# A change to a kernel

A Trainium2 kernel in Tile. Each change is traced through the code before it is run; then its result is given, and at the end why.

## The inputs

From the reference program:

~~~python
D_MODEL = 1024
BATCH = 1
SEQ = 256
DEPTH = 1
CONV_DIM = D_MODEL
CONV_WIDTH = 31
GMLP_DIM = D_MODEL
GMLP_HEADS = 8
GMLP_HEAD_DIM = GMLP_DIM // GMLP_HEADS
CHUNK = 128
N_EXPERTS = 32
TOP_K = 4
D_EXPERT = D_MODEL
SWIGLU_ALPHA = 1.702
SWIGLU_LIMIT = 7.0
MOE_BLOCK = 256
LN_EPS = 1e-5
DEEPNORM_ALPHA = (2.0 * DEPTH) ** 0.25
DEEPNORM_BETA = (8.0 * DEPTH) ** -0.25
N_MOD = 6
IN_WIDTHS = (CONV_DIM, CONV_DIM, GMLP_DIM, GMLP_DIM, D_MODEL, D_MODEL)
IN_DIM = sum(IN_WIDTHS)
IN_SPLITS = tuple(int(s) for s in np.cumsum(IN_WIDTHS)[:-1])
kernel_name = "conformer_gmlp_moe_deepnorm_block"
_first_inputs = setup_inputs
_narrow_inputs = setup_inputs
~~~

The reference program's inputs, by name, type and shape:

~~~text
x: float32 [1, 256, 1024]
c: float32 [1, 1024]
w_ada: float32 [1, 1024, 6144]
b_ada: float32 [1, 6144]
w_in: float32 [1, 1024, 6144]
b_in: float32 [1, 6144]
conv_w: float32 [1, 31, 1024]
conv_b: float32 [1, 1024]
ln_a_g: float32 [1, 1024]
ln_a_b: float32 [1, 1024]
w_pa: float32 [1, 1024, 1024]
b_pa: float32 [1, 1024]
ln_v_g: float32 [1, 1024]
ln_v_b: float32 [1, 1024]
w_s: float32 [1, 8, 128, 128]
b_s: float32 [1, 8, 128]
w_pb: float32 [1, 1024, 1024]
b_pb: float32 [1, 1024]
w_out: float32 [1, 1024, 1024]
b_out: float32 [1, 1024]
post1_g: float32 [1, 1024]
post1_b: float32 [1, 1024]
w_router: float32 [1, 1024, 32]
b_router: float32 [1, 32]
w_up: float32 [1, 32, 1024, 2048]
b_up: float32 [1, 32, 2048]
w_down: float32 [1, 32, 1024, 1024]
b_down: float32 [1, 32, 1024]
post2_g: float32 [1, 1024]
post2_b: float32 [1, 1024]
~~~

## The kernel

This version passes the check below. Parts that the changes do not touch are left out, as marked.

~~~python
from contextlib import ExitStack
import concourse.bass as bass
import concourse.tile as tile
from concourse import mybir
from concourse._compat import with_exitstack
F32 = mybir.dt.float32
F32R = mybir.dt.float32r
BF16 = mybir.dt.bfloat16
I32 = mybir.dt.int32
U32 = mybir.dt.uint32
AF = mybir.ActivationFunctionType
ALU = mybir.AluOpType
AX = mybir.AxisListType
ET = mybir.EngineType
PSUM = bass.MemoryType.PSUM
P = 128
D = 1024
T = 256
KC = D // P
NE = 32
# ... lines 21 to 26 left out
NRAW = 4
# ... lines 28 to 33 left out
def tile_decoder_block(ctx: ExitStack, tc: tile.TileContext,
                       x, c, w_ada, b_ada, w_in, b_in, conv_w, conv_b, ln_a_g, ln_a_b, w_pa, b_pa,
                       ln_v_g, ln_v_b, w_s, b_s, w_pb, b_pb, w_out, b_out, post1_g, post1_b,
                       w_router, b_router, w_up, b_up, w_down, b_down, post2_g, post2_b, out):
    nc = tc.nc
    V, S, G, PE = nc.vector, nc.scalar, nc.gpsimd, nc.tensor
    cst = ctx.enter_context(tc.tile_pool(name="cst", bufs=1))
    wp = ctx.enter_context(tc.tile_pool(name="wp", bufs=UNITS))
# ... lines 42 to 46 left out
    ctx.enter_context(tc.manual_schedule(engines={ET.PE, ET.SP}))
    in_order = tc.manual_schedule(engines={ET.Activation, ET.DVE, ET.Pool})
    in_order.__enter__()
    def dbg(name, ap):
        if DBG is not None:
            DBG(nc, name, ap)
    def unit(name, dtype=F32):
        return wp.tile([P, 2048], dtype, tag="w", name=name)
    def unit_kt(name, dtype=F32):
        return unit(name, dtype).rearrange("p (k t) -> p k t", k=KC)
    def unit_jd(name, dtype=F32):
        return unit(name, dtype).rearrange("p (j d) -> p j d", j=2)
    def kt(t):
        return t.rearrange("p (k t) -> p k t", k=KC)
    def jd(t):
        return t.rearrange("p (j d) -> p j d", j=2)
    def hilo(name):
        return [unit_kt(name + "h", F32R), unit_kt(name + "l", F32R)]
    def ztile(name):
        return psz.tile([P, 512], F32, tag="z", name=name)
    def ttile(name):
        return pst.tile([P, 512], F32, tag="t", name=name)
    def ytile(name):
        return psy.tile([P, 512], F32, tag="y", name=name)
    xt = unit_jd("xt")
    U_a, U_b = unit("U_a"), unit("U_b")
    U_c, U_d, U_e, U_f = unit("U_c"), unit("U_d"), unit("U_e"), unit("U_f")
    acc = unit_kt("acc")
    raws = [unit_kt(f"raw{i}") for i in range(NRAW)]
    hls = [hilo(f"hl{i}") for i in range(2)]
    hT = cT = hilo("hT")
    gT = mT = hilo("gT")
    xn, sgA, h2 = jd(U_a), kt(U_a), jd(U_a)
    sgB, h2T = kt(U_b), kt(U_b)
    vt, uT = jd(U_c), kt(U_d)
    scale2, shift2 = U_c[:, :D], U_d[:, :D]
    wT, bs = [U_e[:, i * D:(i + 1) * D].rearrange("p (h t) -> p h t", h=8) for i in range(2)]
    gate2, bdn = U_e[:, :D], U_e[:NE, D:]
    sg, sq = kt(U_f), kt(U_f)
    plan = [(w_ada, h * T) for h in range(8)]
    taken = [0, 0]
    start_raws = (raws + [acc] + [kt(u) for u in (U_b, U_c, U_d, U_e)])[:8]
    def raw_of(i):
        return start_raws[i] if i < 8 else raws[i % NRAW]
    released = set()
    def fetch():
        while taken[1] < len(plan):
            i = taken[1]
            last = i - NRAW if i >= 8 + NRAW else i % NRAW if i > 7 else None
            if last is not None and last not in released:
                return
            w, col0 = plan[i]
            nc.sync.dma_start(raw_of(i), w[0].rearrange("(k p) n -> p k n", p=P)[:, :, col0:col0 + T])
            taken[1] += 1
    def take(w, col0):
        i = taken[0]
        assert i < taken[1] and plan[i][1] == col0 and plan[i][0].tensor.name == w.tensor.name, (i, col0)
        taken[0] += 1
        return i
    def release(i):
        released.add(i)
        fetch()
    rows = pp1.tile([P, 4, P], F32, name="rows")
    V.memset(rows, 0.0)
# ... lines 111 to 113 left out
    crow = pp1.tile([KC, P], F32, name="crow")
# ... lines 115 to 126 left out
    def bcast_row(src, name):
        t = pp1.tile([P, D], F32, tag="bc", name=name, bufs=3)
        nc.sync.dma_start(t, src.to_broadcast([P, D]))
        return t
    zp = pp1.tile([P, KC * (T + TAPS - 1)], F32, name="zp")
    ws_raw = zp[:, :D].rearrange("p (h s) -> p h s", h=8)
    zpv = zp.rearrange("p (k t) -> p k t", k=KC)
    yo = [zp[:, i * 512:(i + 1) * 512] for i in range(2)]
    rsw = zp[:, 1024:1024 + T]
    gate1 = pp1.tile([P, D], F32, name="gate1")
    ident = cst.tile([P, P], F32, name="ident")
    G.memset(ident, 0.0)
    G.affine_select(out=ident, in_=ident, compare_op=ALU.not_equal, fill=1.0, base=0,
                    pattern=[[-1, P]], channel_multiplier=1)
# ... lines 141 to 146 left out
    G.iota(iota, pattern=[[1, P]], base=0, channel_multiplier=0, allow_small_or_imprecise_dtypes=True)
    iotap = cst.tile([P, 1], F32, name="iotap")
    G.iota(iotap, pattern=[[0, 1]], base=0, channel_multiplier=1, allow_small_or_imprecise_dtypes=True)
    iotaq = cst.tile([P, 4], F32, name="iotaq")
    G.iota(iotaq, pattern=[[-1, 4]], base=0, channel_multiplier=1, allow_small_or_imprecise_dtypes=True)
    fg, bg, pg, late = [], [], [], []
    def run_late():
        while late:
            late.pop(0)()
    def work(n, p=0):
        for i in range(n):
            for q in (fg, bg, fg, pg):
                if q:
                    q.pop(0)()
        for _ in range(min(4 if p < 48 else 0, len(fg))):
            fg.pop(0)()
    def rsqrt_ops(y, v, t, scale=1.0):
        yi = y.bitcast(I32)
        ops = [lambda: V.tensor_scalar(v, v, scale, EPS, op0=ALU.mult, op1=ALU.add),
               lambda: V.tensor_scalar(yi, v.bitcast(I32), 1, None, op0=ALU.logical_shift_right),
               lambda: V.tensor_scalar(yi, yi, -1, 0x5F3759DF, op0=ALU.mult, op1=ALU.add)]
        for _ in range(3):
            if v.shape[-1] == 1:
                ops += [lambda: V.scalar_tensor_tensor(t, y, v, y, op0=ALU.mult, op1=ALU.mult)]
            else:
                ops += [lambda: V.tensor_tensor(t, y, y, ALU.mult), lambda: V.tensor_tensor(t, t, v, ALU.mult)]
            ops += [lambda: V.tensor_scalar(t, t, -0.5, 1.5, op0=ALU.mult, op1=ALU.add),
                    lambda: V.tensor_tensor(y, y, t, ALU.mult)]
# ... lines 175 to 181 left out
    def affine_ops(dst, src, g, b, name):
        ops, mu, rs = ln_ops(src, name)
        return ops + [lambda: V.scalar_tensor_tensor(dst, src, mu, g, op0=ALU.subtract, op1=ALU.mult),
                      lambda: V.scalar_tensor_tensor(dst, dst, rs, b, op0=ALU.mult, op1=ALU.add)]
# ... lines 186 to 197 left out
    def split_into(dst, k, full):
        S.activation(dst[0][:, k, :], full, AF.Copy)
        late.append(lambda: V.tensor_tensor(dst[1][:, k, :], full, dst[0][:, k, :], ALU.subtract))
    pr = cst.tile([P, 4, P], F32, name="pr")
    cond = cst.tile([P, KC], F32, name="cond")
    modc = cst.tile([P, 16], F32, name="modc")
    def mod_rows(h):
        unit_no = take(w_ada, h * T)
        w = raw_of(unit_no)
        ps = ytile(f"psmod{h}")
        for kk in range(2):
            for g in range(4):
                k = g * 2 + kk
                PE.matmul(ps[g * 32:(g + 1) * 32, :T], cond[:, k:k + 1].to_broadcast([P, 32]),
# ... lines 212 to 214 left out
        return r, lambda: S.activation(r, ps[:, :T], AF.Copy)
    def mod_col(h, r):
        tp = ttile(f"tpmod{h}")
        for q in range(2):
            PE.matmul(tp[:, q:q + 1], r[:, q * P:(q + 1) * P], gsel, start=True, stop=True)
        V.scalar_tensor_tensor(modc[:, h * 2:(h + 1) * 2], tp[:, 0:2], 1.0 if h >= 4 else 0.0,
# ... lines 221 to 230 left out
    def split_upto(n):
        while nsplit[0] <= min(n, len(parts) - 1):
# ... lines 233 to 240 left out
            S.activation(hl[0][:, :, cs], raw[:, :, cs], AF.Copy)
# ... lines 242 to 249 left out
    def mm3(ps, a, b):
        for k in range(KC):
            PE.matmul(ps, a[0][k], b[0][k], start=k == 0, stop=False)
            PE.matmul(ps, a[0][k], b[1][k], start=False, stop=False)
        for k in range(KC):
            PE.matmul(ps, a[1][k], b[0][k], start=False, stop=k == KC - 1)
    def ksl(a, lo, hi):
        return [a[:, k, lo:hi] for k in range(KC)]
# ... lines 258 to 276 left out
    def run_steps(steps):
        after = None
        for i, (p, f) in enumerate(steps):
            if p is not None:
# ... lines 281 to 283 left out
            ev = f()
            if after:
                after()
            after = ev
            if p is not None:
# ... lines 289 to 293 left out
    def conv_tap(w, k):
        i = w * KC + k
        return pr[:, 1 + i // 124, i % 124:i % 124 + 1]
    def tap(k, w):
        if w == 0:
            V.tensor_scalar(acc[:, k, :], zpv[:, k, 0:T], conv_tap(0, k), pr[:, 0, 48 + k:49 + k],
                            op0=ALU.mult, op1=ALU.add)
        else:
            V.scalar_tensor_tensor(acc[:, k, :], zpv[:, k, w:w + T], conv_tap(w, k), acc[:, k, :],
                                   op0=ALU.mult, op1=ALU.add)
    def pool_tap(k, w):
        if w == 0:
            S.activation(acc[:, k, :], zpv[:, k, 0:T], AF.Identity, scale=conv_tap(0, k), bias=pr[:, 0, 48 + k:49 + k])
        else:
            t = pp1.tile([P, T], F32, tag="ptap", name=f"pt{k}_{w}", bufs=3)
            S.activation(t, zpv[:, k, w:w + T], AF.Copy, scale=conv_tap(w, k))
            G.tensor_tensor(acc[:, k, :], acc[:, k, :], t, ALU.add)
    def emit_gate(ch, ps):
        S.activation(sg[:, ch, :], ps, AF.Sigmoid, bias=pr[:, 0, 8 + ch:9 + ch])
    def emit_val(ch, ps):
        V.scalar_tensor_tensor(zpv[:, ch, TAPS - 1:], ps, pr[:, 0, ch:ch + 1], sg[:, ch, :],
                               op0=ALU.add, op1=ALU.mult)
# ... lines 316 to 320 left out
    def emit_v(j, u, ps):
        V.tensor_tensor(vt[:, j, u * T:(u + 1) * T], ps, row_bc["bv"][:, u * T:(u + 1) * T], ALU.add)
        late.append(lambda: S.activation(vt[:, j, u * T:(u + 1) * T], vt[:, j, u * T:(u + 1) * T], AF.Gelu))
    def emit_u(ch, ps):
        S.activation(uT[:, ch, :], ps, AF.Gelu, bias=pr[:, 0, 16 + ch:17 + ch])
# ... lines 326 to 330 left out
        G.affine_select(out=ws_raw, in_=ws_raw, compare_op=ALU.is_ge, fill=0.0, base=0,
                        pattern=[[0, 8], [-1, P]], channel_multiplier=1)
    def ws_T(hh):
        tp = ttile(f"tpws{hh}")
        for q in range(4):
            transpose(tp[:, q * P:(q + 1) * P], ws_raw[:, hh * 4 + q, :])
        return lambda: S.activation(wT[:, hh * 4:(hh + 1) * 4, :], tp.rearrange("p (h t) -> p h t", h=4), AF.Copy)
    def mix(h):
        tp = ttile(f"tpmix{h}")
        for j in range(2):
            PE.matmul(tp[:, j * P:(j + 1) * P], vt[:, j, h * P:(h + 1) * P], wT[:, h, :], start=True, stop=True)
        def ev():
            gf = pp1.tile([P, T], F32, tag="chk", name=f"gf{h}", bufs=2)
            V.tensor_tensor(gf.rearrange("p (j t) -> p j t", j=2), tp[:, :T].rearrange("p (j t) -> p j t", j=2),
                            bs[:, h:h + 1, :].to_broadcast([P, 2, P]), ALU.add)
            V.tensor_tensor(gf, gf, uT[:, h, :], ALU.mult)
            split_into(gT, h, gf)
        return ev
    mods = [(dst[:, q * T:(q + 1) * T], 8 + i * 4 + q)
            for i, dst in enumerate((gate1, shift2, scale2, gate2)) for q in range(4)]
    pend = []
    def mod_a():
        dst, h = mods.pop(0)
        r, ev = mod_rows(h)
        pend.append((dst, h, r))
        return ev
    def mod_b():
        dst, h, r = pend.pop(0)
        ps = ytile(f"psbc{h}")
        PE.matmul(ps[:, :T], gsel.to_broadcast([P, P]), r, start=True, stop=False)
        for q in range(2):
            row = h * 2 + q
            PE.matmul(ps[:, q * P:(q + 1) * P], ident[:, row:row + 1].to_broadcast([P, P]), rows[:, 3, :],
                      start=False, stop=q == 1)
        return lambda: S.activation(dst, ps[:, :T], AF.Copy)
    def emit_sig(dst, col):
        return lambda ch, ps: S.activation(dst[:, ch, :], ps, AF.Sigmoid, bias=pr[:, 0, col + ch:col + ch + 1])
    def emit_pb(ch, ps):
        V.scalar_tensor_tensor(sgB[:, ch, :], ps, pr[:, 0, 80 + ch:81 + ch], sgB[:, ch, :], op0=ALU.add, op1=ALU.mult)
    def emit_pa(ch, ps):
        V.scalar_tensor_tensor(sgA[:, ch, :], ps, pr[:, 0, 72 + ch:73 + ch], sgA[:, ch, :], op0=ALU.add, op1=ALU.mult)
# ... lines 372 to 374 left out
    wr = cst.tile([P, KC, NE], F32, name="wr")
# ... lines 376 to 383 left out
    def loads_v():
        nc.sync.dma_start(br, b_router.to_broadcast([P, NE]))
        row_bc.update(bv=bcast_row(b_in[:, 3 * D:4 * D], "bv"), lvg=bcast_row(ln_v_g, "lvg"),
                      lvb=bcast_row(ln_v_b, "lvb"))
        nc.sync.dma_start(bs.rearrange("p h t -> p (h t)"), b_s.rearrange("o h t -> o (h t)").to_broadcast([P, D]))
# ... lines 389 to 391 left out
    def first_expert():
        V.tensor_scalar(tri, iota, iotap, None, op0=ALU.is_gt)
# ... lines 394 to 402 left out
        V.tensor_scalar(kbase[:, 0:1], gf0, iotap, 65536.0, op0=ALU.is_equal, op1=ALU.mult)
        V.tensor_tensor(kbase[:, 0:1], kbase[:, 0:1], iotap, ALU.subtract)
    ag = dense_cm(w_in, D, hT, emit_gate, "ag")
    av = dense_cm(w_in, 0, hT, emit_val, "av")
    vv = dense_tm(w_in, 3 * D, hT, emit_v, "v")
    uu = dense_cm(w_in, 2 * D, hT, emit_u, "u")
    gb = dense_cm(w_in, 5 * D, hT, emit_sig(sgB, 40), "gb")
    ga = dense_cm(w_in, 4 * D, hT, emit_sig(sgA, 32), "ga")
# ... lines 411 to 425 left out
    def chan_sum(src, name):
        ps = ytile(name)
# ... lines 428 to 431 left out
        return csum, lambda: S.activation(csum, ps[:, :T], AF.Copy, scale=-1.0 / D if src is acc else 1.0 / D)
    def to_rows(col, name):
        ps = ytile(name)
        for j in range(2):
            PE.matmul(ps[:, j * P:(j + 1) * P], col[:, j:j + 1].to_broadcast([P, P]), ident, start=True, stop=True)
# ... lines 437 to 441 left out
    def conv_mean1():
        sums["mean"], ev = chan_sum(acc, "psmu")
        return ev
    def conv_mean2():
        ps = ytile("psmub")
        PE.matmul(ps[:, :T], gsel.to_broadcast([P, P]), sums["mean"], start=True, stop=True)
        def ev():
            for k in range(KC):
                V.tensor_tensor(acc[:, k, :], acc[:, k, :], ps[:, :T], ALU.add)
                S.activation(sq[:, k, :], acc[:, k, :], AF.Square)
        return ev
    def conv_var0():
        sums["var"], ev = chan_sum(sq, "psvar")
        return ev
    def conv_var1():
        ps = ytile("psvarc")
        for j in range(2):
            PE.matmul(ps[:, j:j + 1], sums["var"][:, j * P:(j + 1) * P], gsel, start=True, stop=True)
        def ev():
            V.tensor_copy(cm[:, :, 0], ps[:, 0:2])
            run(rsqrt_ops(cm[:, :, 1], cm[:, :, 0], cm[:, :, 2]))
        return ev
    def conv_var2():
        ps = to_rows(cm[:, :, 1], "psvarb")
        def ev():
            S.activation(rsw, ps, AF.Copy)
            for k in range(KC):
                fg.append(lambda k=k: conv_a(k))
                if k:
                    fg.append(lambda k=k - 1: conv_b_(k))
            fg.append(lambda: conv_b_(KC - 1))
        return ev
    def conv_a(k):
        V.scalar_tensor_tensor(acc[:, k, :], acc[:, k, :], pr[:, 0, 56 + k:57 + k], rsw, op0=ALU.mult, op1=ALU.mult)
        S.activation(sq[:, k, :], acc[:, k, :], AF.Sigmoid, bias=pr[:, 0, 64 + k:65 + k])
    def conv_b_(k):
        V.scalar_tensor_tensor(acc[:, k, :], acc[:, k, :], pr[:, 0, 64 + k:65 + k], sq[:, k, :],
                               op0=ALU.add, op1=ALU.mult)
        split_into(cT, k, acc[:, k, :])
    def pre_pa():
        flush()
        bout = row_bc["bout"]
        V.tensor_tensor(bout, bout, gate1, ALU.mult)
        for j in range(2):
            fg.append(lambda j=j: V.scalar_tensor_tensor(xt[:, j, :], xt[:, j, :], ALPHA, bout,
                                                         op0=ALU.mult, op1=ALU.add))
# ... lines 488 to 496 left out
    def wo_step(j, n, u):
        if u == 0:
            wops[n] = ztile(f"wop{j}{n}")
        ps = wops[n]
        mm3(ps[:, u * T:(u + 1) * T], [ksl(a, j * P, (j + 1) * P) for a in mT],
            [ksl(a, 0, T) for a in hl_of(wo[n * 4 + u * 2])])
        def ev():
            cols = slice(n * 512, (n + 1) * 512)
            V.tensor_tensor(yo[n], ps, gate1[:, cols], ALU.mult)
            V.tensor_tensor(xt[:, j, cols], yo[n], xt[:, j, cols], ALU.add)
            if n == 0:
                wops["ln"] = affine_ops(xt[:, j, :], xt[:, j, :], row_bc["p1g"], row_bc["p1b"], f"lnp{j}")
            wops["ln"].pop(0)()
            if n:
                fg.extend(wops["ln"] + affine_ops(h2[:, j, :], xt[:, j, :], scale2, shift2, f"ln2{j}"))
        return ev if u else None
# ... lines 513 to 515 left out
    def lookahead(seq, i):
        lim = [q for q, _ in seq[i:] if q is not None][:3]
        return max(seq[i][0], min(lim[-1], seq[i][0] + (2 if seq[i][0] < 63 else 4)))
    upto, nmod = -1, 8
    for i, (p, f) in enumerate(seq):
        if f is mod_a:
            plan.append((w_ada, nmod * T))
            nmod += 1
        elif p is not None:
# ... lines 525 to 529 left out
    transpose(tpc[:, :KC], crow)
    S.activation(cond, tpc[:, :KC], AF.Sigmoid)
    V.tensor_tensor(cond, cond, tpc[:, :KC], ALU.mult)
    lnx = [ln_ops(xt[:, j, :], f"ln0{j}") for j in range(2)]
    both(lnx[0][0], lnx[1][0])
    for j in range(2):
        V.tensor_scalar(xn[:, j, :], xt[:, j, :], lnx[j][1], lnx[j][2], op0=ALU.subtract, op1=ALU.mult)
    rs_ = {}
    xps = []
    for h in range(9):
        if h < 8:
            rs_[h], ev = mod_rows(h)
            ev()
        if h == 1:
            tp = ttile("tp_rows")
            for i in range(4):
                transpose(tp[:, i * P:(i + 1) * P], rows[:, i, :])
            V.tensor_copy(pr.rearrange("p a b -> p (a b)"), tp)
            for kp in range(KC // 2):
# ... lines 549 to 556 left out
        if h > 4:
            for k in (2 * (h - 5), 2 * (h - 5) + 1):
                hf = pp1.tile([P, T], F32, tag="chk", name=f"hf{k}", bufs=2)
                V.tensor_scalar(hf, xps[k // 2][:, k % 2 * T:(k % 2 + 1) * T], modc[:, 8 + k:9 + k], modc[:, k:k + 1],
                                op0=ALU.mult, op1=ALU.add)
# ... lines 562 to 565 left out
    def reg(i, hi, engs):
        return nc.values_load(tabi[0:1, i:i + 1], min_val=0, max_val=hi, engines=engs)
    def load_expert(r):
        e = reg(r, NE - 1, [ET.SP]) if r else nc.values_load(e0i, min_val=0, max_val=NE - 1, engines=[ET.SP])
        kw = {} if r == 0 else dict(cond=nact_l > r - 1)
        tiles = []
        for h in range(2):
            for q in range(4):
                t = unit(f"u{r}{h}{q}").rearrange("p (k a n) -> p k a n", k=2, a=2)
                nc.sync.dma_start(t.rearrange("p k a n -> p (k a) n"), w_up[0][bass.ds(e, 1)].rearrange(
                    "o (p k) (a n) -> p (o k a) n", p=P, a=2)[:, q * 4:(q + 1) * 4, h * 512:(h + 1) * 512], **kw)
                tiles.append(t)
        for q in range(4):
            t = unit(f"d{r}{q}").rearrange("p (k n) -> p k n", k=2)
            nc.sync.dma_start(t, w_down[0][bass.ds(e, 1), q * T:(q + 1) * T, :].rearrange(
                "o (k p) n -> p (o k) n", p=P), **kw)
            tiles.append(t)
        return tiles
    run_steps(seq)
    flush()
    run_late()
    first = load_expert(0)
    dbg("x1", xt)
    dbg("h2", h2)
    p1.__exit__(None, None, None)
    wk = ctx.enter_context(tc.tile_pool(name="wk", bufs=1))
    zb = [ztile(f"zb{i}") for i in range(4)]
    tb = [ttile(f"tb{i}") for i in range(2)]
    yb = [ytile(f"yb{i}") for i in range(2)]
    xh, xl = hT
    aTh, aTl = gT
    (xmh, amh), (xml, aml) = [[t[:, :, i * P:(i + 1) * P] for i in range(2)] for t in gT]
    bup = wk.tile([P, 512], F32, name="bup")
    nc.gpsimd.dma_start(bup, b_up[0].rearrange("e (q n) -> (e q) n", n=512))
    nc.gpsimd.dma_start(bdn, b_down[0])
    stage = [[t.rearrange("p k t -> p (k t)")[:, i * D:(i + 1) * D] for t in hls[0]] for i in range(2)]
    def parts_ahead(srcs):
        def part(i):
            hi, lo = [t[:, i % 2 * 512:(i % 2 + 1) * 512] for t in stage[i // 2 % 2]]
            S.activation(hi, srcs[i], AF.Copy)
            V.tensor_tensor(lo, srcs[i], hi, ALU.subtract)
            return hi, lo
        done = [part(i) for i in range(3)]
        for i in range(len(srcs)):
            if i + 3 < len(srcs):
                done.append(part(i + 3))
            yield done[i]
    def up_parts(U):
        return parts_ahead([U[k // 2][:, k % 2, a, :] for k in range(KC) for a in range(2)])
    def down_parts(Dt):
        return parts_ahead([Dt[k // 2][:, k % 2, n * 512:(n + 1) * 512] for k in range(KC) for n in range(2)])
    early = up_parts(first[0:4])
    early_w = next(early)
    for j in range(2):
        js = slice(j * P, (j + 1) * P)
        for i, tp in enumerate((tb, yb)[j]):
            ks = slice(i * 4, i * 4 + 4)
            for k in range(4):
                transpose(tp[:, k * P:(k + 1) * P], h2[:, j, i * 4 + k:D:KC])
            v = tp.rearrange("p (k t) -> p k t", k=4)
            S.activation(h2T[:, ks, js], v, AF.Copy)
            S.activation(xh[:, ks, js], v, AF.Copy)
            V.tensor_tensor(xl[:, ks, js], v, xh[:, ks, js], ALU.subtract)
    logits = cst.tile([P, 2, NE], F32, name="logits")
    lgT = cst.tile([P, T], F32, name="lgT")
    m8 = cst.tile([P, 2, 8], F32, name="m8")
    i8 = cst.tile([P, 2, 8], U32, name="i8")
    i8f = cst.tile([P, 2, 4], F32, name="i8f")
    ew = cst.tile([P, 2, 4], F32, name="ew")
    es = cst.tile([P, 2, 2], F32, name="es")
    wd = cst.tile([P, 2, NE], F32, name="wd")
    oh = cst.tile([P, 4, NE], F32, name="oh")
    wdT = cst.tile([NE, T], F32, name="wdT")
    cnt = cst.tile([NE, 4], F32, name="cnt")
    mkT = cst.tile([NE, T], F32, name="mkT")
    cmp = cst.tile([NE, NE], F32, name="cmp")
    wR = cst.tile([P, 2, NE], F32, name="wR")
    trow = cst.tile([1, 4, NE], F32, name="trow")
    tabi = cst.tile([1, 40], I32, name="tabi")
    mR = cst.tile([P, 2, NE], BF16, name="mR")
    pos = cst.tile([P, 2, NE], F32, name="pos")
    sel = wk.tile([P, 4, NE], F32, name="sel")
    bupT = wk.tile([P, 16, NE], F32, name="bupT")
    def top_experts():
        for kk in range(2):
            for g in range(4):
                PE.matmul(tb[0][g * NE:(g + 1) * NE, :T], wr[:, g * 2 + kk, :], h2T[:, g * 2 + kk, :],
                          start=kk == 0, stop=kk == 1)
        S.activation(lgT, tb[0][:, :T], AF.Copy)
        for j in range(2):
            PE.matmul(tb[1][:, j * NE:(j + 1) * NE], lgT[:, j * P:(j + 1) * P], esel, start=True, stop=True)
        V.tensor_tensor(logits, tb[1][:, :2 * NE].rearrange("p (j e) -> p j e", j=2),
                        br[:, None, :].to_broadcast([P, 2, NE]), ALU.add)
        for j in range(2):
            V.max(m8[:, j, :], logits[:, j, :])
            V.max_index(i8[:, j, :], m8[:, j, :], logits[:, j, :])
            V.tensor_scalar(ew[:, j, :], m8[:, j, 0:4], m8[:, j, 0:1], None, op0=ALU.subtract)
        V.tensor_copy(i8f, i8[:, :, 0:4])
        S.activation(ew, ew, AF.Exp)
        V.tensor_reduce(es[:, :, 0], ew, axis=AX.X, op=ALU.add)
        V.reciprocal(es[:, :, 1], es[:, :, 0])
        V.tensor_tensor(ew, ew, es[:, :, 1:2].to_broadcast([P, 2, 4]), ALU.mult)
        for j in range(2):
            for q in range(4):
                V.tensor_scalar(oh[:, q, :], iota[:, :NE], i8f[:, j, q:q + 1], ew[:, j, q:q + 1],
                                op0=ALU.is_equal, op1=ALU.mult)
            V.tensor_tensor(oh[:, 0:2, :], oh[:, 0:2, :], oh[:, 2:4, :], ALU.add)
            V.tensor_tensor(wd[:, j, :], oh[:, 0, :], oh[:, 1, :], ALU.add)
    def counts():
        for j in range(2):
            transpose(yb[0][:NE, j * P:(j + 1) * P], wd[:, j, :])
    def counts_v():
        V.tensor_copy(wdT, yb[0][:NE, :T])
        V.tensor_scalar(mkT, wdT, 0.0, None, op0=ALU.is_gt)
        V.tensor_reduce(cnt[:, 0:1], mkT, axis=AX.X, op=ALU.add)
        V.scalar_tensor_tensor(cnt[:, 1:2], cnt[:, 0:1], 64.0, kbase[:NE, 0:1], op0=ALU.mult, op1=ALU.add)
    def ranks():
        PE.matmul(yb[1][:NE, :NE], cnt[:, 1:2].to_broadcast([NE, NE]), ident[:NE, :NE], start=True, stop=True)
    def ranks_v():
        V.tensor_scalar(cmp, yb[1][:NE, :NE], cnt[:, 1:2], None, op0=ALU.is_gt)
        V.tensor_reduce(cnt[:, 2:3], cmp, axis=AX.X, op=ALU.add)
        V.tensor_scalar(perm[:NE, :], iota[:NE, :NE], cnt[:, 2:3], None, op0=ALU.is_equal)
    def tables():
        PE.matmul(tb[0][0:1, :NE], cnt[:, 0:1], perm[:NE, :], start=True, stop=True)
        PE.matmul(tb[0][0:1, NE:2 * NE], iotap[:NE, :], perm[:NE, :], start=True, stop=True)
        for j in range(2):
            PE.matmul(tb[1][:, j * NE:(j + 1) * NE], wdT[:, j * P:(j + 1) * P], perm[:NE, :], start=True, stop=True)
        PE.matmul(yb[0][:, :NE], iotap[:NE, 0:1].to_broadcast([NE, P]), perm[:NE, :], start=True, stop=True)
    def tables_v():
        V.tensor_copy(trow[:, 0:2, :], tb[0][0:1, :2 * NE].rearrange("p (a e) -> p a e", a=2))
        V.tensor_copy(tabf[:, 0:NE], trow[:, 1, :])
        for q, lim in enumerate((0.0, 32.0, 64.0, 128.0)):
            V.tensor_scalar(trow[:, 2, 1:], trow[:, 0, 1:], lim, None, op0=ALU.is_gt)
            V.tensor_reduce(tabf[:, 32 + q:33 + q], trow[:, 2, 1:], axis=AX.X, op=ALU.add)
        V.tensor_copy(tabi, tabf)
    def weights_v():
        V.tensor_copy(wR, tb[1][:, :2 * NE].rearrange("p (j e) -> p j e", j=2))
        V.tensor_scalar(mR, wR, 0.0, None, op0=ALU.is_gt)
        for q in range(4):
            V.tensor_scalar(sel[:, q, :], yb[0][:, :NE], 4.0, iotaq[:, q:q + 1], op0=ALU.mult, op1=ALU.is_equal)
    def positions():
        pp = yb[1]
        PE.matmul(pp[:, 0:NE], tri, mR[:, 0, :], start=True, stop=True)
        PE.matmul(pp[:, NE:2 * NE], tri, mR[:, 1, :], start=True, stop=False)
        PE.matmul(pp[:, NE:2 * NE], onesb, mR[:, 0, :], start=False, stop=True)
    def positions_v():
        V.tensor_scalar(pos, wR, 0.0, 1000.0, op0=ALU.is_le, op1=ALU.mult)
        V.tensor_tensor(pos, pos, yb[1][:, :2 * NE].rearrange("p (j e) -> p j e", j=2), ALU.add)
    def up_biases(q):
        for b in range(4):
            cc = q * 4 + b
            PE.matmul(yb[0][:, cc * NE:(cc + 1) * NE], bup[:, b * P:(b + 1) * P], sel[:, q, :],
                      start=True, stop=True)
    def up_biases_v():
        V.tensor_copy(bupT.rearrange("p c r -> p (c r)"), yb[0])
    def down_biases():
        for n in range(2):
            for j in range(2):
                PE.matmul((tb, yb)[n][j], wdT[:, j * P:(j + 1) * P], bdn[:, n * 512:(n + 1) * 512], start=True, stop=True)
    def down_biases_v(n, j):
        cols = slice(n * 512, (n + 1) * 512)
        t = wk.tile([P, 512], F32, tag="gsl"[j], name=f"bd{j}{n}", bufs=1)
        V.tensor_tensor(t, (tb, yb)[n][j], gate2[:, cols], ALU.mult)
        V.scalar_tensor_tensor(yacc[:, j, cols], xt[:, j, cols], ALPHA, t, op0=ALU.mult, op1=ALU.add)
    yacc = xt
    gate2w = wk.tile([P, D], F32, name="gate2w")
    cengs = [ET.PE, ET.Activation, ET.DVE]
    def preload():
        t = cst.tile([P, 1], F32, tag="pre", name="pre", bufs=2)
        S.activation(t, gsel, AF.Sigmoid)
    def spread(ops, n):
        return [ops[i:i + n] for i in range(0, len(ops), n)]
    def large_up(banks, ahead, w, between):
        for i in range(2 * KC):
            k, a = i // 2, i % 2
            w = w or next(ahead)
            for c in range(4):
                o = banks[c][:, a * T:(a + 1) * T]
                ws = [t[:, c * P:(c + 1) * P] for t in w]
                PE.matmul(o, ws[0], xh[:, k, :], start=i == 0, stop=False)
                PE.matmul(o, ws[0], xl[:, k, :], start=False, stop=False)
                PE.matmul(o, ws[1], xh[:, k, :], start=False, stop=i == 2 * KC - 1)
            w = None
            run(between[i] if i < len(between) else [])
    def large_act(r, h, banks):
        nm = f"e{r}L{h}"
        ops = []
        for i in range(0, 4, 2):
            g, s, l = [wk.tile([P, 512], F32, tag=t, name=f"{nm}{t}{i}") for t in "gsl"]
            g2, l2 = [t.rearrange("p (c t) -> p c t", c=2) for t in (g, l)]
            cs = slice(h * 4 + i, h * 4 + i + 2)
            def lin(c, src, g2=g2, l2=l2):
# ... lines 758 to 762 left out
            ops += lin(i, banks[i]) + lin(i + 1, banks[i + 1]) + [
                lambda g=g, s=s: S.activation(s, g, AF.Sigmoid, scale=SWISH),
                lambda l=l: V.tensor_scalar(l, l, -LIMIT, 1.0, op0=ALU.max, op1=ALU.add),
                lambda g=g, s=s: V.tensor_tensor(g, g, s, ALU.mult),
                lambda g=g, l=l: V.tensor_tensor(g, l, g, ALU.mult),
                lambda g2=g2, cs=cs: S.activation(aTh[:, cs, :], g2, AF.Copy),
                lambda g2=g2, cs=cs: V.tensor_tensor(aTl[:, cs, :], g2, aTh[:, cs, :], ALU.subtract)]
        return ops
    def large_down(r, Dt, between):
        nm = f"e{r}Ly"
        for i, w in enumerate(down_parts(Dt)):
            k, n = i // 2, i % 2
            for j in range(2):
                js = slice(j * P, (j + 1) * P)
                o = zb[j * 2 + n]
                PE.matmul(o, aTh[:, k, js], w[0], start=k == 0, stop=False)
                PE.matmul(o, aTh[:, k, js], w[1], start=False, stop=False)
                PE.matmul(o, aTl[:, k, js], w[0], start=False, stop=k == KC - 1)
            run(between[i] if i < len(between) else [])
        for j in range(2):
            for n in range(2):
                cols = slice(n * 512, (n + 1) * 512)
                t = wk.tile([P, 512], F32, tag="gsl"[n], name=f"{nm}t{j}{n}")
                V.scalar_tensor_tensor(t, zb[j * 2 + n], wR[:, j, r:r + 1], gate2w[:, cols],
                                       op0=ALU.mult, op1=ALU.mult)
                V.tensor_tensor(yacc[:, j, cols], yacc[:, j, cols], t, ALU.add)
    def one_hots(r):
        Gt = wk.tile([P, 2, P], F32, tag="G", name=f"G{r}", bufs=2)
        Gw = wk.tile([P, 2, P], F32, tag="Gw", name=f"Gw{r}", bufs=2)
        for j in range(2):
            V.tensor_scalar(Gt[:, j, :], iota, pos[:, j, r:r + 1], None, op0=ALU.is_equal)
        for j in range(2):
            V.tensor_scalar(Gw[:, j, :], iota, pos[:, j, r:r + 1], wR[:, j, r:r + 1],
                            op0=ALU.is_equal, op1=ALU.mult)
        return Gt, Gw
# ... lines 798 to 811 stand in the diff
            V.tensor_copy(xT[:, 0:4, :M], tps[0][:, :, :M])
            S.activation(xT[:, 4:8, :M], tps[1][:, :, :M], AF.Copy)
        tp = yb[0]
        for j in range(2):
            for g in range(ng):
                PE.matmul(tp[g * M:(g + 1) * M, j * P:(j + 1) * P], Gw[:, j, :M], ident, start=True, stop=True)
        return lambda: V.tensor_copy(gwT, tp[:, :T].rearrange("p (j t) -> p j t", j=2))
    def swiglu(r, h, M, zs, act):
        C = 512 * M // P
        g, s, l = [wk.tile([P, 512], F32, tag=t, name=f"e{r}M{M}{h}{t}")[:, :C] for t in "gsl"]
        V.tensor_scalar(g, zs[0], LIMIT, None, op0=ALU.min)
        S.activation(s, g, AF.Sigmoid, scale=SWISH)
# ... lines 824 to 844 stand in the diff
        w = next(ahead)
        for a in range(2):
            PE.matmul(zs[a], sel[:, a * 2 + h, r:r + 1].to_broadcast([P, P]), bup, start=True, stop=False)
        for k in range(KC):
            for a in range(2):
                PE.matmul(zs[a], xmh[:, k, :], w[0], start=False, stop=False)
                PE.matmul(zs[a], xmh[:, k, :], w[1], start=False, stop=False)
                PE.matmul(zs[a], xml[:, k, :], w[0], start=False, stop=k == KC - 1)
                w = next(ahead, None)
            if k in pieces:
                pieces[k]()
    def medium_T(act, h):
        for b in range(4):
            transpose(tb[h][:, b * P:(b + 1) * P], act[:, h, b * P:(b + 1) * P])
        hilo_of((amh, aml), slice(h * 4, h * 4 + 4), tb[h].rearrange("p (k m) -> p k m", k=4))
    def medium_down(r, Dt, act, gwT, Y):
        ahead = down_parts(Dt)
        for k in range(KC):
            if k == 4:
                medium_T(act, 1)
            for n in range(2):
                w = next(ahead)
                PE.matmul(yb[n], amh[:, k, :], w[0], start=k == 0, stop=False)
                PE.matmul(yb[n], amh[:, k, :], w[1], start=False, stop=False)
# ... lines 869 to 888 stand in the diff
                    for g in range(ng):
# ... lines 890 to 902 stand in the diff
        def nest(lst):
            if not lst:
                return
            (cond, M), rest = lst[0], lst[1:]
            with tc.If(cond) as cm:
                f(M)
            if rest:
                with cm.Else():
                    nest(rest)
        lst = [(nact > r - 1, 32)]
        for n, M in ((n32, 64), (n64, 128), (n128, 256)):
# ... lines 914 to 955 stand in the diff
        counts, counts_v, ranks, ranks_v, tables, tables_v, weights_v, positions, positions_v)] + [
        [lambda q=q: up_biases(q)] for q in range(4)] + [[up_biases_v]])
# ... lines 958 to 978 stand in the diff
            state["hot"] = one_hots(order[s])
            while True:
                slot(s)
                s += 1
                if s in stops or s == NE:
                    break
# ... lines 985 to 991 stand in the diff
    p2g, p2b = pg2[:, 0], pg2[:, 1]
    S.dma_start(p2g, post2_g.to_broadcast([P, D]))
    S.dma_start(p2b, post2_b.to_broadcast([P, D]))
    for j in range(2):
        run(affine_ops(yacc[:, j, :], yacc[:, j, :], p2g, p2b, f"lnf{j}"))
        nc.sync.dma_start(out[0, j * P:(j + 1) * P, :], yacc[:, j, :])
_INS = ["x", "c", "w_ada", "b_ada", "w_in", "b_in", "conv_w", "conv_b", "ln_a_g", "ln_a_b", "w_pa", "b_pa",
        "ln_v_g", "ln_v_b", "w_s", "b_s", "w_pb", "b_pb", "w_out", "b_out", "post1_g", "post1_b",
        "w_router", "b_router", "w_up", "b_up", "w_down", "b_down", "post2_g", "post2_b"]
_OUTS = [((1, T, D), "float32")]
def kernel(**inputs):
    import numpy as _np
    import concourse.bacc as _bacc
    import concourse.tile as _tile
    from concourse import mybir as _mybir
    from concourse.bass_utils import run_bass_kernel_spmd as _run
    nc = _bacc.Bacc("TRN2", target_bir_lowering=False, num_devices=1)
    arrays, args = {}, []
    for name in _INS:
        a = _np.ascontiguousarray(inputs[name])
        arrays[f"in_{name}_dram"] = a
        args.append(nc.dram_tensor(f"in_{name}_dram", a.shape, _mybir.dt.from_np(a.dtype), kind="ExternalInput").ap())
    for i, (shape, dtype) in enumerate(_OUTS):
        dt = _mybir.dt.from_np(_np.dtype(dtype))
# ... lines 1016 to 1021 left out
~~~

## The check

Each version is built for the chip and then run in the instruction-level simulator with its race detector on. The run must end, and the outputs must be finite and agree with the reference within bounds. A version can fail by a data race, a semaphore race, a deadlock, NaN or inf, wrong values, a read of memory that it has not written, or a refusal by the build. The simulator fills memory that was never written with NaN and refuses most reads of bytes that still belong to an earlier tile. Tile gives a tile its slot at its first write; tiles of one tag take their slots in the order in which the code first writes them, while other ready work may be reordered; a deadlock over slots is found when the kernel is built. The race detector takes semaphore waits and drains, with what follows from them, as order. Queue order serves between TensorE's matmuls and transposes, except in the row-tile case below; on another engine it does not order a compute instruction's write after an earlier compute instruction's read, whatever the distance. It also counts as data races, when nothing orders them, two engines on one PSUM bank and 32-partition quadrant, reads included; two matmuls from different row tiles of one tiling mode into one bank and quadrant; and two Pool instructions in which different Q7 cores both read or both write the same 16 partitions, the cores being counted from each operand's start partition. A wait on an engine's compute instruction covers its earlier compute instructions. Most reads of SBUF or PSUM bytes last written under another tensor's name are refused, padding included.

## Change 1, to the kernel above

~~~diff
--- before.py
+++ after.py
@@ -798,14 +798,14 @@
     def hilo_of(dst, ks, src):
         S.activation(dst[0][:, ks, :], src, AF.Copy)
         V.tensor_tensor(dst[1][:, ks, :], src, dst[0][:, ks, :], ALU.subtract)
-    def gather(r, M, Gt, Gw, xT, gwT):
+    def gather(r, M, Gt, Gw, xT, gwT, split=False):
         ng = P // M
         tps = [t.rearrange("p (k m) -> p k m", k=4) for t in tb]
         for kp in range(2):
             for k in range(4):
                 for j in range(2):
                     PE.matmul(tps[kp][:, k, :M], h2[:, j, kp * 4 + k:D:KC], Gt[:, j, :M], start=j == 0, stop=j == 1)
-        if M == P:
+        if split:
             for kp in range(2):
                 hilo_of((xmh, xml), slice(kp * 4, kp * 4 + 4), tps[kp])
         else:
@@ -824,21 +824,24 @@
         V.tensor_scalar(l, zs[1], LIMIT, -LIMIT, op0=ALU.min, op1=ALU.max)
         V.tensor_tensor(g, g, s, ALU.mult)
         V.scalar_tensor_tensor(act[:, h, :C], l, 1.0, g, op0=ALU.add, op1=ALU.mult)
-    def small_up(r, U, h, M, xT, act, mid=None):
+    def small_up(r, U, h, M, xT, act, banks, mid=None):
         ng = P // M
         C = 512 // ng
-        z = zb[h * 2].rearrange("p (a n) -> p a n", a=2)
+        z = banks[0].rearrange("p (a n) -> p a n", a=2)
+        zs = [z[:, a, :C] for a in range(2)] if ng > 1 else banks
         for a in range(2):
             for g in range(ng):
-                PE.matmul(z[g * M:(g + 1) * M, a, :C], sel[:, a * 2 + h, r:r + 1].to_broadcast([P, M]),
-                          bup[:, g * C:(g + 1) * C], start=a == 0, stop=False)
+                PE.matmul(zs[a][g * M:(g + 1) * M], sel[:, a * 2 + h, r:r + 1].to_broadcast([P, M]),
+                          bup[:, g * C:(g + 1) * C], start=a == 0 or ng == 1, stop=False)
         for k in range(KC):
-            for g in range(ng):
-                PE.matmul(z[g * M:(g + 1) * M, :, :C], xT[:, k, :M], U[k // 2][:, k % 2, :, g * C:(g + 1) * C],
-                          start=False, stop=k == KC - 1)
+            w, last = U[k // 2][:, k % 2], k == KC - 1
+            for g in range(ng if ng > 1 else 0):
+                PE.matmul(z[g * M:(g + 1) * M, :, :C], xT[:, k, :M], w[:, :, g * C:(g + 1) * C], start=False, stop=last)
+            for a in range(2 if ng == 1 else 0):
+                PE.matmul(zs[a], xT[:, k, :], w[:, a, :], start=False, stop=last)
             if mid and k == 3:
                 mid()
-        swiglu(r, h, M, [z[:, a, :C] for a in range(2)], act)
+        swiglu(r, h, M, zs, act)
     def medium_up(r, U, h, pieces):
         zs = zb[h * 2:h * 2 + 2]
         ahead = up_parts(U)
@@ -869,20 +872,19 @@
                 PE.matmul(yb[n], aml[:, k, :], w[0], start=False, stop=k == KC - 1)
             if k == 0:
                 swiglu(r, 1, P, zb[2:4], act)
-        scatter(gwT, Y)
-    def act_T(r, aT, act, h, M):
+        scatter(gwT, Y, zb)
+    def act_T(aT, act, h, M, tp):
         nb = 4 * M // P
-        tp = tb[h]
         for b in range(nb):
             transpose(tp[:, b * P:(b + 1) * P], act[:, h, b * P:(b + 1) * P])
         V.tensor_copy(aT[:, h * 4:(h + 1) * 4, :M].rearrange("p (g b) m -> p b g m", b=nb),
                       tp[:, :nb * P].rearrange("p (b g m) -> p b g m", b=nb, g=P // M))
-    def small_down(r, Dt, M, act, aT, gwT, Y):
+    def small_down(Dt, M, act, aT, gwT, Y, banks):
         ng, nb = P // M, 4 * M // P
         py = yb
         for h in range(2):
             if h:
-                act_T(r, aT, act, 1, M)
+                act_T(aT, act, 1, M, tb[1])
             for n in range(2):
                 cols = slice(n * 512, (n + 1) * 512)
                 for b in range(nb):
@@ -890,13 +892,13 @@
                         k = h * 4 + g * nb + b
                         PE.matmul(py[n][g * M:(g + 1) * M, :], aT[:, k, :M], Dt[k // 2][:, k % 2, cols],
                                   start=h == 0 and b == 0, stop=h == 1 and b == nb - 1)
-        scatter(gwT, Y)
-    def scatter(gwT, Y):
+        scatter(gwT, Y, banks)
+    def scatter(gwT, Y, banks):
         for n in range(2):
             cols = slice(n * 512, (n + 1) * 512)
             V.tensor_tensor(Y[:, cols], yb[n], gate2w[:, cols], ALU.mult)
             for j in range(2):
-                ps = zb[n * 2 + j]
+                ps = banks[n * 2 + j]
                 PE.matmul(ps, gwT[:, j, :], Y[:, cols], start=True, stop=True)
                 V.tensor_tensor(yacc[:, j, cols], yacc[:, j, cols], ps, ALU.add)
     def arms(r, f):
@@ -914,42 +916,44 @@
             if r * (M // 2 + 1) <= T * 4:
                 lst.insert(0, (n > r - 1, M))
         nest(lst)
-    def expert(r, W, hot, nxt):
+    def pieces(r, W, hot, aside=False):
         Gt, Gw = hot
         xy = wk.tile([P, D], F32, tag="xy", name=f"xy{r}")
         xT = xy.rearrange("p (k m) -> p k m", k=KC)
         gwT = wk.tile([P, 2, P], F32, tag="gwT", name=f"gwT{r}")
         aT = wk.tile([P, KC, P], F32, tag="aT", name=f"aT{r}")
         act = wk.tile([P, 2, 512], F32, tag="act", name=f"act{r}")
+        z0 = [yb[1], tb[1]] if aside else zb[0:2]
+        z1 = zb[0:2] if aside else zb[2:4]
         def up0(M):
             preload()
             if M == 256:
                 return large_up(zb, up_parts(W[0:4]), None, [])
-            ev = gather(r, M, Gt, Gw, xT, gwT)
-            if M == P:
+            split = M == P and not aside
+            ev = gather(r, M, Gt, Gw, xT, gwT, split)
+            if split:
                 return medium_up(r, W[0:4], 0, {0: ev})
-            small_up(r, W[0:4], 0, M, xT, act)
-            ev()
+            if aside:
+                ev()
+            small_up(r, W[0:4], 0, M, xT, act, z0)
+            if not aside:
+                ev()
         def up1(M):
             preload()
             if M == 256:
                 return large_up(tb + yb, up_parts(W[4:8]), None, spread(large_act(r, 0, zb), 2))
-            if M == P:
+            if M == P and not aside:
                 return medium_up(r, W[4:8], 1, {0: lambda: swiglu(r, 0, P, zb[0:2], act), 4: lambda: medium_T(act, 0)})
-            small_up(r, W[4:8], 1, M, xT, act, lambda: act_T(r, aT, act, 0, M))
+            small_up(r, W[4:8], 1, M, xT, act, z1, lambda: act_T(aT, act, 0, M, zb[2] if aside else tb[0]))
         def down(M):
-            if M >= P:
+            if M >= P and not aside:
                 preload()
-            if M == P:
+            if M == P and not aside:
                 return medium_down(r, W[8:12], act, gwT, xy)
             if M == 256:
                 return large_down(r, W[8:12], spread(large_act(r, 1, tb + yb), 3))
-            small_down(r, W[8:12], M, act, aT, gwT, xy)
-        arms(r, up0)
-        arms(r, up1)
-        hot = one_hots(nxt) if nxt is not None else None
-        arms(r, down)
-        return hot
+            small_down(W[8:12], M, act, aT, gwT, xy, (tb + tb) if aside else zb)
+        return up0, up1, down
     order = [0, 8, 9, 1, 10, 2, 11, 3, 12, 4, 13, 5, 14, 6, 7, 15] + list(range(16, NE))
     top_experts()
     large_up(zb, early, early_w, [[]] * A0 + [[f] for f in (
@@ -958,21 +962,31 @@
     dbg("dt", tabi)
     nact_l = reg(32, NE - 1, [ET.SP])
     loaded = {1: load_expert(order[1])}
+    hot = one_hots(order[1])
+    nact = reg(32, NE - 1, cengs + [ET.SP])
+    n32, n64, n128 = [reg(33 + q, NE - 1, cengs) for q in range(3)]
+    aside = pieces(order[1], loaded.pop(1), hot, True)
+    arms(order[1], aside[0])
     large_up(tb + yb, up_parts(first[4:8]), None, spread(large_act(0, 0, zb), 2))
     V.tensor_copy(gate2w, gate2)
+    loaded[2] = load_expert(order[2])
+    arms(order[1], aside[1])
     large_down(0, first[8:12], spread(large_act(0, 1, tb + yb), 3) + [[], [down_biases], []] + [
         [lambda n=n, j=j: down_biases_v(n, j)] for n in range(2) for j in range(2)])
     in_order.__exit__(None, None, None)
-    state = dict(hot=one_hots(order[1]))
-    nact = reg(32, NE - 1, cengs + [ET.SP])
-    n32, n64, n128 = [reg(33 + q, NE - 1, cengs) for q in range(3)]
+    state = dict(hot=one_hots(order[2]))
+    arms(order[1], aside[2])
     def slot(s):
         if s + 1 in stops or s + 1 == NE:
             nxt = None
         else:
             nxt = order[s + 1]
             loaded[s + 1] = load_expert(nxt)
-        state["hot"] = expert(order[s], loaded.pop(s), state["hot"], nxt)
+        up0, up1, down = pieces(order[s], loaded.pop(s), state["hot"])
+        arms(order[s], up0)
+        arms(order[s], up1)
+        state["hot"] = one_hots(nxt) if nxt is not None else None
+        arms(order[s], down)
     def tail(s):
         with tc.If(nact > order[s] - 1):
             loaded[s] = load_expert(order[s])
@@ -985,7 +999,7 @@
             if s < NE:
                 tail(s)
     stops = (16, 18, 20, 24)
-    for s in range(1, stops[0]):
+    for s in range(2, stops[0]):
         slot(s)
     tail(stops[0])
     pg2 = unit("pg2").rearrange("p (a d) -> p a d", a=2)
~~~

### Trace

1. The diff, hunk by hunk.
   - `gather` takes `split` in place of the test `M == P`.
   - `small_up` takes `banks`, and for `ng == 1` it uses two whole banks.
   - `act_T` takes its PSUM tile `tp`; `small_down` and `scatter` take `banks`.
   - `expert` becomes `pieces`, returning `up0, up1, down`. With `aside` the banks are `z0 = [yb[1], tb[1]]`, `z1 = zb[0:2]`, half 0's transposes in `zb[2]`, scatter in `tb + tb`.
   - Rank `order[1]` = 8 is interleaved with expert 0: its `up0` before expert 0's second `large_up`, its `up1` before `large_down`, its `down` after it. The register loads and `load_expert(order[2])` move up, and the loop starts at 2.

2. `gather` and `small_up` at M=128, aside. `split` is False, so `xT[:, 0:4, :128]` is copied from `tps[0]` by Vector and the other half by Scalar. `ng` = 1, C = 512, `zs = banks`. The bias matmuls have `start` True in each bank, since `a == 0 or ng == 1`. The trips k=0..7 add `w[:, a, :]`, 512 columns, and `last` comes at k=7. At M=64, C=256, `z[:, a, :C]` fills one bank, and only a=0 starts, per quadrant group. This is the first-matmul-clears-the-bank idiom that the Trainium skill's PSUM page gives. Shapes and accumulation hold.

3. Does the 256 arm exist for rank 8? It would run `large_up(zb, ...)` over expert 0's unread `zb`. The test is `r * (M // 2 + 1) <= T * 4`: 8·129 = 1032 against 1024, false. The arms are 32, 64 and 128 only.

4. PSUM contents across the interleave.
   - During `aside[0]`, `zb` holds expert 0's first half. The arm uses `tb` (gather), `yb[0]` (gwT) and `yb[1]`, `tb[1]` (z0). With aside, `ev()` runs before `small_up`, so `yb[0]` is read out. `tb[1]` is copied to `xT` before z0 reuses it.
   - During `aside[1]`, `tb + yb` holds expert 0's second half. `zb` was drained by `large_act(0, 0, zb)`, in pairs inside the 16 trips. The arm uses `zb[0:3]`.
   - During `aside[2]`, `large_down` has emitted the `zb` evacuations. `tb` and `yb` were read by `down_biases_v`. Scatter reuses `tb[0]`, `tb[1]` for n=1 after Vector's add for n=0, a tracked dependence.
   No PSUM content is lost.

5. `wk` tags. `xy8`, `gwT8`, `aT8`, `act8` have one slot each, and the next `pieces` call comes only in `slot(2)`, after `aside[2]`. G and Gw have `bufs=2`, for ranks 8 and 9. Tags g, s, l are taken in turn by `swiglu`, `large_act`, `down_biases_v` and `large_down`, each finishing before the next first write in program order. Closed.

6. Slots of tag "w". Does rank 8's `up0` get its four units in time? The named units printed before the experts are xt, U_a to U_f, acc, four raws, four of `hls`, two of `hT`, two of `gT`: 1+6+1+4+4+2+2 = 20. `UNITS` is in a left-out line, so bounds have to be worked out. All twenty are in use across the first phase, so `UNITS` should be at least 20.

7. Upper bound on `UNITS`, in bytes per partition.
   - One unit is 2048·4 = 8192.
   - `wk` holds bup 2048, sel 512, bupT 8192/4 = 2048, gate2w 4096, g/s/l 6144, xy 4096, gwT 1024, aT 4096, act 4096, G 2048 and Gw 2048: 32256.
   - Printed `cst` tiles: ident 512, iota 512, pr 2048, wr 1024, lgT 1024, wdT 1024, mkT 1024, oh 512, trow 512, logits, wd, wR and pos 256 each, and small ones near 800. That is about 10000 before the unprinted ones.
   - The Trainium skill's SBUF page leaves about 208 KiB = 212992 usable.
   - With 21 units: 172032 + 32256 + 10000 = 214288, over. With 20: 206096, which fits.
   So 20 is the value consistent with the passing code, unless the builder's budget is larger.

8. Which of the twenty stay live during expert 0? xt (as `yacc`), U_a (`h2`, read by every gather), U_e (`gate2` and `bdn`, read by `down_biases` and `down_biases_v` inside `large_down`), `hT` two (`xh, xl`), `gT` two (`aTh, aTl`), `hls[0]` two (`stage`). That is 9. U_b (`h2T`) is released after `top_experts`. Weights can hold 20 − 9 = 11 slots.

9. The claims run in code order on SP. `first` claims 12, then `load_expert(8)` claims W1[0], W1[1] and so on.
   - Before `aside[0]`, PE has finished only `large_up(zb, early, ...)`, which releases first[0:4].
   - 11 slots plus 4 releases serve 15 claims: first[0..11] and W1[0..2]. W1[3] is the 16th claim.
   - `aside[0]` reads `U[k // 2]` for k=6,7, which is W1[3].
   - The next release would be first[4], read by `large_up(tb + yb, up_parts(first[4:8]), ...)`. That comes after `arms(order[1], aside[0])` on PE, whose order is fixed by `tc.manual_schedule(engines={ET.PE, ET.SP})`.
   - W1[0:3] are not released earlier, since their readers sit in that same If.

10. Does anything else release a slot? U_e's copy `V.tensor_copy(gate2w, gate2)` is after `aside[0]`, and its later readers are later still. `stage` is cycled by every split. The old order put the whole first expert ahead of rank 8, so first[4:12] freed slots without rank 8's weights; that property is gone here. The If waits for W1[3]'s DMA, which waits for a slot freed behind the If: a cycle.

11. Other deadlock places. `aside[1]` needs W1[4:8]; by then eight more slots would be free, so it adds nothing. `nact` on SP is queued behind W1's loads, but no SP instruction sits inside the arms.

12. Weighing. Arithmetic, banks and tags hold. The slot count falls one short under `UNITS` = 20, on every schedule, because PE and SP order is fixed. The forecast is a slot deadlock found at the build; the remaining doubt is the unprinted `UNITS`.

Verdict before the run: it deadlocks (chance of passing: 30 in 100).

### Result

The version deadlocked.

~~~text
DeadlockException: Deadlock detected!
Tile u803_3972 (needed by I-3973, InstDMACopy from kernel.py::575) is waiting for a slot of tag 'w' of pool 'wp' (bufs=20); all of that tag's slots are held by U_a_78, U_e_82, d00_3561, d01_3563, d02_3565, d03_3567, gTh_95, gTl_96, hTh_93, hTl_94, hl0h_89, hl0l_90, u010_3553, u011_3555, u012_3557, u013_3559, u800_3966, u801_3968, u802_3970, xt_77.
Tile G1_5381 (needed by I-5383, InstTensorScalarPtr from kernel.py::793) is waiting for a slot of tag 'G' of pool 'wk' (bufs=2); all of that tag's slots are held by G8_3990, G9_4820.
Tile Gw1_5382 (needed by I-5385, InstTensorScalarPtr from kernel.py::795) is waiting for a slot of tag 'Gw' of pool 'wk' (bufs=2); all of that tag's slots are held by Gw8_3991, Gw9_4821.
If the tiles on a line above must be live at the same time, raise bufs= for their tag or give some of them another tag.
  line 1031, in kernel: with _tile.TileContext(nc) as tc:
~~~

## Trying a fix

Steps 8 and 9 found this fault. The message confirms `bufs=20`: nine held slots are not weights, `U_e_82` among them, eight hold `u010` to `d03`, three hold `u800` to `u802`, and `u803` waits. One slot must come free before `aside[0]`; ending `U_e` early costs no space.

~~~diff
--- before.py
+++ after.py
@@ -963,4 +963,9 @@
     nact_l = reg(32, NE - 1, [ET.SP])
     loaded = {1: load_expert(order[1])}
+    down_biases()
+    for n in range(2):
+        for j in range(2):
+            down_biases_v(n, j)
+    V.tensor_copy(gate2w, gate2)
     hot = one_hots(order[1])
     nact = reg(32, NE - 1, cengs + [ET.SP])
@@ -969,9 +974,7 @@
     arms(order[1], aside[0])
     large_up(tb + yb, up_parts(first[4:8]), None, spread(large_act(0, 0, zb), 2))
-    V.tensor_copy(gate2w, gate2)
     loaded[2] = load_expert(order[2])
     arms(order[1], aside[1])
-    large_down(0, first[8:12], spread(large_act(0, 1, tb + yb), 3) + [[], [down_biases], []] + [
-        [lambda n=n, j=j: down_biases_v(n, j)] for n in range(2) for j in range(2)])
+    large_down(0, first[8:12], spread(large_act(0, 1, tb + yb), 3))
     in_order.__exit__(None, None, None)
     state = dict(hot=one_hots(order[2]))
~~~

With the last uses of `bdn` and `gate2` before `aside[0]`, `U_e` serves `u803`; 12 weight slots plus four releases cover 16 claims. `tb` and `yb` are free there, and `yacc` is still set before any expert adds. The count has no spare slot. Later claims follow `first[4:8]` and the arms' releases. A hidden fault in the interleaved arms, until now never simulated, is the main risk. Chance of passing: 77 in 100.

The patched version deadlocked.

~~~text
DeadlockException: Deadlock detected!
Tile u810_3974 (needed by I-3975, InstDMACopy from kernel.py::575) is waiting for a slot of tag 'w' of pool 'wp' (bufs=20); all of that tag's slots are held by U_a_78, d00_3561, d01_3563, d02_3565, d03_3567, gTh_95, gTl_96, hTh_93, hTl_94, hl0h_89, hl0l_90, u010_3553, u011_3555, u012_3557, u013_3559, u800_3966, u801_3968, u802_3970, u803_3972, xt_77.
Tile G1_5381 (needed by I-5383, InstTensorScalarPtr from kernel.py::793) is waiting for a slot of tag 'G' of pool 'wk' (bufs=2); all of that tag's slots are held by G8_4007, G9_4820.
Tile Gw1_5382 (needed by I-5385, InstTensorScalarPtr from kernel.py::795) is waiting for a slot of tag 'Gw' of pool 'wk' (bufs=2); all of that tag's slots are held by Gw8_4008, Gw9_4821.
If the tiles on a line above must be live at the same time, raise bufs= for their tag or give some of them another tag.
[cut]
~~~

### A second try, on top of the first

The first fault is gone: `u803` has a slot and `U_e` is off the list. A second one now shows. The tag's 20 slots are eight other tiles, eight of `first[4:12]` and `u800` to `u803`; `u810` must wait for a slot of `u800` to `u803`, which `aside[0]` reads, or of `first[4:8]`, which PE reads behind `aside[0]`. All that arm reads of rank 8 is placed, so something else ties it to SP. `nact` does: its load names `cengs + [ET.SP]`, and change 1 put its use before expert 0's second half while SP reaches it only after all of `load_expert(order[1])`. Likely a load for several engines is placed as one unit, so PE waits for SP and SP for PE. The load needs only `tabi` and can precede the weights.

~~~diff
--- before.py
+++ after.py
@@ -962,4 +962,5 @@
     dbg("dt", tabi)
     nact_l = reg(32, NE - 1, [ET.SP])
+    nact = reg(32, NE - 1, cengs + [ET.SP])
     loaded = {1: load_expert(order[1])}
     down_biases()
@@ -969,5 +970,4 @@
     V.tensor_copy(gate2w, gate2)
     hot = one_hots(order[1])
-    nact = reg(32, NE - 1, cengs + [ET.SP])
     n32, n64, n128 = [reg(33 + q, NE - 1, cengs) for q in range(3)]
     aside = pieces(order[1], loaded.pop(1), hot, True)
~~~

SP then loads `nact` before any claim that waits, so `aside[0]` needs nothing queued behind `u810`. Large_up then frees `first[4:8]`, the arm frees `u800` to `u803`, and the later claims follow. The original loop ran its arms with SP waiting on weight slots, so the If itself should not need SP. The joint placement is inferred from the message, and races or values in the new interleave remain untested. Chance of passing: 72 in 100.

The patched version passed the check.

The run confirms the patch: the `w` tag closes and the outputs agree with the reference, though which arms the inputs took is not shown; it was not run on a chip. Both edits together cure the fault; the `nact` move was not tested alone, and its joint placement stays inferred. "which PE reads" is false: Activation and DVE read those units in `parts_ahead`. "before any claim that waits" is too wide: the twelfth claim of `first` stands ahead of `nact` on SP and waits too, but for a slot freed by expert 0's first half, not for an arm. `down_biases` loses its place among `large_down`'s trips. Claiming `W[4:12]` after `aside[0]`, in place of the `nact` move and on top of the first edit, is another, untried mend.

## Why change 1 failed

By the statement of the check, a slot is taken at first write, in code order within a tag. So every claim up to the last tile that an arm reads must be served by slots that are free or come free without that arm. An early arm likewise cannot wait for a load that SP's fixed order puts behind claims whose slots come free only in or after that arm; that the arm waits for SP's part of the load of `nact` is inferred from the two tries. Before the change, expert 0's `large_down` preceded the load of `nact` and every arm, so all its units came free first.

On a chip. The build stops while the instructions are being ordered, so no program exists and nothing reaches a chip.

The trace in hindsight. The forecast was right, by the right cause. Step 9 decided it: "11 slots plus 4 releases serve 15 claims" and W1[3] as the 16th. The nine live units of step 8 and the sums of step 7 recount.

One detail of steps 9 and 12 is false: they rest the releases on PE's fixed order, but expert 0's weight units are read by Activation and DVE, in `parts_ahead`; PE reads only the `stage` copies. `in_order` holds those two engines in code order, so the count and the verdict stand.

Step 11's dismissal does not hold. With the slot supplied, the first try still deadlocked, and the patched version, which only moves the load of `nact` ahead of rank 8's weights, passed. That no SP instruction sits inside the arms did not settle it, since the arms wait for `nact` itself.

Steps 6, 7 and 9 rested on `UNITS`, a left-out line, inferred as 20; `bufs=20` settles that doubt.

To carry over. When a change moves a consumer ahead of the instructions that release its tag's slots, count the tag's live tiles plus claims up to the last tile the consumer reads, and compare with `bufs` plus the tag's releases that do not wait for the consumer. If the consumer is conditional, check too that the load of its condition is not queued behind claims that wait for the consumer or for what follows it.
